# A change to a kernel

A Trainium2 kernel in raw Bass. Each change is traced through the code before it is run; then its result is given, and at the end why.

## The inputs

From the reference program:

~~~python
D_MODEL = 1024
BATCH = 1
SEQ = 512
DEPTH = 1
DEC_BATCH = 8
DEC_SEQ = 8
PAST_LEN = 1024
PAGE_SIZE = 128
MIX_WIDTH = D_MODEL
ATTN_WIDTH = MIX_WIDTH // 2
LRU_WIDTH = MIX_WIDTH - ATTN_WIDTH
N_HEADS = 4
V_DIM = ATTN_WIDTH // N_HEADS
QK_DIM = V_DIM // 2
N_LRU_BLOCKS = 8
LRU_BLOCK = LRU_WIDTH // N_LRU_BLOCKS
CONV_W = 4
LRU_C = 8.0
IN_WIDTH = 3 * ATTN_WIDTH + 2 * LRU_WIDTH
N_GROUPS = 4
EXPERTS_PER_GROUP = 8
N_EXPERTS = N_GROUPS * EXPERTS_PER_GROUP
TOP_K = 2
D_EXPERT = D_MODEL // 4
Q_BLOCK = 128
LN_EPS = 1e-5
DEEPNORM_ALPHA = (2 * DEPTH) ** 0.25
DEEPNORM_BETA = (8 * DEPTH) ** -0.25
kernel_name = 'hymba_diffattn_rglru_hmoe_step'
F32 = jnp.float32
~~~

The reference program's inputs, by name, type and shape:

~~~text
x_prompt: float32 [1, 512, 1024]
x_sample: float32 [8, 8, 1024]
cache_k: float32 [1, 80, 128, 4, 128]
cache_v: float32 [1, 80, 128, 4, 128]
state_h: float32 [1, 8, 512]
state_conv: float32 [1, 8, 3, 512]
page_table: int32 [8, 8]
w_in: float32 [1, 1024, 2560]
lambda_q1: float32 [1, 64]
lambda_k1: float32 [1, 64]
lambda_q2: float32 [1, 64]
lambda_k2: float32 [1, 64]
subln_g: float32 [1, 128]
conv_w: float32 [1, 4, 512]
conv_b: float32 [1, 512]
w_rg_a: float32 [1, 8, 64, 64]
b_rg_a: float32 [1, 8, 64]
w_rg_x: float32 [1, 8, 64, 64]
b_rg_x: float32 [1, 8, 64]
lru_lambda: float32 [1, 512]
w_out: float32 [1, 1024, 1024]
ln1_g: float32 [1, 1024]
ln1_b: float32 [1, 1024]
w_group_router: float32 [1, 1024, 4]
b_group_router: float32 [1, 4]
w_expert_router: float32 [1, 1024, 32]
b_expert_router: float32 [1, 32]
w_gate_e: float32 [1, 32, 1024, 256]
w_up_e: float32 [1, 32, 1024, 256]
w_down_e: float32 [1, 32, 256, 1024]
ln2_g: float32 [1, 1024]
ln2_b: float32 [1, 1024]
~~~

## The kernel

This version passes the check below. Parts that the changes do not touch are left out, as marked.

~~~python
from contextlib import ExitStack
# ... lines 2 to 8 stand in the diff
NPG = PAST // PAGE
TS = NB * SD
T = SEQ + TS
NT = (T + P - 1) // P
KD = D // P
NH, W = 4, 512
# ... lines 15 to 19 left out
XLW = XSEG + NB * SSEG
NG, EPG, NE, FE = 4, 8, 32, 256
CAP = 64
RING = 3
PAIR0 = NE // 2
PAIRS = PAIR0 + 9
NPAIR = PAIRS + 1
ROUND0, ROUNDS = PAIR0 // RING, PAIRS // RING
TAB0 = 2 * RING * (ROUND0 - 1)
NEXTRA = 2 * PAIRS - NE
I_PAIRS, I_TAB = 0, 1
# ... lines 31 to 36 stand in the diff
GUW, DW = 2 * KD * FE, 2 * D
TILEW = GUW + DW
A_XT = 0
A_V = 0
A_XL = 4608
A_LRU = A_XL + 4 * XLW + 4
# ... lines 43 to 52 left out
A_MOE = RING * 2 * TILEW
A_X1T = A_MOE
A_QZ = A_QD + NB * NH * 32
A_RT = A_X1T + KD * T
A_X = A_QZ + NH * 2 * SEQ
A_MORE = A_X - 4 * D
# ... lines 59 to 62 left out
def build(nc, A, O):
    es = ExitStack()
    with es:
        def sem(name):
# ... lines 67 to 74 stand in the diff
                n *= d
            v = arena[:, at:at + n]
            if len(dims) == 2:
                v = v.rearrange("p (a b) -> p a b", b=dims[1])
            if len(dims) == 3:
                v = v.rearrange("p (a b c) -> p a b c", b=dims[1], c=dims[2])
            return v
        top = [A_SM]
        def small(*dims):
            n = 1
            for d in dims:
                n *= d
            at = top[0]
            top[0] += n
            assert top[0] <= A_END, top[0]
            return area(at, *dims)
        rtop = [A_RT]
        def rtemp(*dims):
            n = 1
            for d in dims:
                n *= d
            at = rtop[0]
            rtop[0] += n
            assert rtop[0] <= A_X, rtop[0]
            return area(at, *dims)
        xT = area(A_XT, KD, T)
# ... lines 101 to 107 stand in the diff
        vn = area(A_VN, NT, W)
        qz = area(A_QZ, NH, 2, SEQ)
        qd = area(A_QD, NB, NH, 32)
        x = area(A_X, NT, D)
        lng, lnb = area(A_LN, D), area(A_LN + D, D)
# ... lines 113 to 134 left out
        oTr = area(A_STG + 3 * W, NB, 32)
        wout = area(A_WIN, KD, D)
        x1T = area(A_X1T, KD, T)
        xg = [area(A_MOE, D), area(A_MORE, D), area(A_MORE + D, D)]
        xTm = area(A_MOE + D, KD, P)
# ... lines 140 to 146 stand in the diff
        ident = small(P)
        qcur = small(NH, 32)
        prm = small(4, 40)
        ends = small(4, 36)
        cl = small(4, 4)
# ... lines 152 to 155 left out
        mx, sm, rc = small(2, 2, NH), small(2, 2, NH), small(2, 2, NH)
        st = small(12)
        mv = small(NT, 2)
        ss = small(NH)
        coef = small(4)
# ... lines 161 to 175 stand in the diff
        L = rtemp(NT, NG + NE)
        rexp = rtemp(NT, NG + 1)
        gmax, m1, m2 = rtemp(NT), rtemp(NT), rtemp(NT)
        gfirst, efirst = rtemp(NT), rtemp(2, NT)
        goh, oh1, oh2, t8, wi = rtemp(NT, NG), rtemp(NT, EPG), rtemp(NT, EPG), rtemp(NT, EPG), rtemp(NT, EPG)
        ek = rtemp(2 * NT, NE)
        ekx = rtemp(2 * NT, NE)
# ... lines 183 to 197 stand in the diff
        assert RING == 3 and I_PREV < 48 and 2 * T // (CAP + 1) <= NEXTRA
        s_x = [sem(f"x_in{t}") for t in range(NT)]; s_win0 = sem("w_in_first_half"); s_win = [sem(f"w_in{i}") for i in range(2)]
        s_par = sem("params_in"); s_bdin = sem("gate_blocks_in"); s_pt = sem("page_table_in")
# ... lines 201 to 224 left out
        s_x1d = sem("x1_stored"); s_x1t = sem("x1_transposed"); s_x1e = [sem(f"x1T_half{i}") for i in range(2)]
        s_lgt = sem("logits_psum")
        s_ln2 = sem("ln2_params_in")
        s_re = sem("route_exp_in"); s_rx = sem("route_exp"); s_oh = sem("choice_onehots"); s_rk = sem("ranks_psum")
        s_ab = sem("slot_onehots"); s_tab = sem("slot_table_psum"); s_idx = sem("slot_table_ready"); s_xinfo = sem("further_experts"); s_info = sem("routing_done")
        s_wgu = [[sem(f"w_gate_up{i}_{u}") for u in range(2)] for i in range(RING)]
        s_wd = [[sem(f"w_down{i}_{u}") for u in range(2)] for i in range(RING)]
        s_gi = sem("gather_index"); s_gx = [sem(f"rows_gathered{i}") for i in range(RING)]; s_xt = sem("rows_transposed")
# ... lines 233 to 244 stand in the diff
        XL, GL, Q, K_, V_ = 3, 4, 0, 1, 2
        ORDER = [XL, GL, Q, K_, V_]
# ... lines 247 to 256 left out
        def full_rounds(engine, further=0):
            return engine.value_load(info[0:1, I_FULL:I_FULL + 1], min_val=ROUND0, max_val=(PAIRS - further) // RING)
        def moe_size(engine):
            return full_rounds(engine), [engine.value_load(info[0:1, I_REST + n:I_REST + n + 1], min_val=0, max_val=1) for n in range(RING - 1)]
        block = es.enter_context(nc.Block())
        @block.sync
        def _(sp):
            for t in range(NT - 1):
                sp.dma_start(x[:, t, :], A["x_prompt"][0, t * P:(t + 1) * P, :]).then_inc(s_x[t], 16)
            sp.dma_start(x[0:TS, NT - 1, :], A["x_sample"].rearrange("b s d -> (b s) d")).then_inc(s_x[NT - 1], 16)
            for n, c in enumerate(ORDER):
                if n >= 2:
                    sp.wait_ge(s_pj, [4, 8, 20][n - 2])
                src = w_in[:, c * W:(c + 1) * W].rearrange("(k p) n -> p k n", p=P)
                if n == 0:
                    sp.dma_start(win[0][:, 0:KD // 2, :], src[:, 0:KD // 2, :]).then_inc(s_win0, 16)
                    src, at = src[:, KD // 2:, :], KD // 2
                else:
                    at = 0
                sp.dma_start(win[n % 2][:, at:, :], src).then_inc(s_win[n % 2], 16)
            ck = A["cache_k"][0].rearrange("n s h d -> (n s) (h d)")
            n_phys = A["cache_k"].shape[1]
            sp.wait_ge(s_pt, 16)
            def keys(b, u, ready):
                at = [sp.value_load(ptab[0:1, bass.ds(b * NPG + g, 1)], min_val=0, max_val=n_phys - 1) for g in range(NPG)]
                ready()
                for g in range(NPG):
                    sp.dma_start(kpages[u][:, g, :], ck[bass.ds(at[g] * PAGE, PAGE), :]).then_inc(s_kin[u], 16)
            keys(0, 0, lambda: sp.wait_ge(s_pj, 29))
            keys(1, 1, lambda: None)
            with sp.Fori(1, NB // 2) as jb:
                for u in range(2):
                    b = 2 * jb + u
                    def keys_free():
                        sp.wait_ge(s_ktp[1], 4 * b - 4)
                        sp.sem_inc(s_sturn, 1)
                    keys(b, u, keys_free)
            sp.wait_ge(s_ktp[1], 4 * NB)
            sp.dma_start(wout[:, :, :], A["w_out"][0].rearrange("(k p) n -> p k n", p=P)).then_inc(s_wo, 16)
# ... lines 296 to 298 left out
            def load_gate_up(e, at, done):
                sp.dma_start(arena[:, at:at + GUW // 2], wg[bass.ds(e * D, D), :].rearrange("(p k) f -> p (k f)", p=P)).then_inc(done, 16)
                sp.dma_start(arena[:, at + GUW // 2:at + GUW], wu[bass.ds(e * D, D), :].rearrange("(p k) f -> p (k f)", p=P)).then_inc(done, 16)
            def load_down(e, at, done):
                sp.dma_start(area(at, 2, D), wd[bass.ds(e * FE, FE), :].rearrange("(a p) d -> p a d", p=P)).then_inc(done, 16)
            sp.wait_ge(s_cat, 1)
            sp.wait_ge(s_out, 16 * 6)
            sp.wait_ge(s_kout[0], 16 * 3)
            sp.wait_ge(s_kout[1], 16 * 2)
            for slot in range(RING):
                if slot == RING - 1:
                    sp.wait_ge(s_op, NT)
                for u in range(2):
                    at = (2 * slot + u) * TILEW
                    load_gate_up(2 * slot + u, at, s_wgu[slot][u])
                    load_down(2 * slot + u, at + GUW, s_wd[slot][u])
            def next_pair(prev, slot, expert):
                experts = [expert(u) for u in range(2)]
                for u in range(2):
                    sp.wait_ge(s_gu[u], RING * prev + slot + 1)
# ... lines 319 to 325 stand in the diff
                for slot in range(RING):
                    next_pair(prev, slot, lambda u: 2 * RING * (prev + 1) + 2 * slot + u)
            def from_table(prev, slot):
                next_pair(prev, slot, lambda u: sp.value_load(
# ... lines 330 to 342 stand in the diff
                    sp.dma_start(O["y_prompt"][0, t * P:(t + 1) * P, :], x[:, t, :]).then_inc(s_res, 16)
                else:
                    sp.wait_ge(s_last, 1)
                    sp.dma_start(O["y_sample"].rearrange("b s d -> (b s) d"), x[0:TS, t, :]).then_inc(s_res, 16)
            sp.wait_ge(s_res, 16 * NT)
        @block.gpsimd
        def _(q):
# ... lines 350 to 360 left out
            for at, name in ((4, "conv_b"), (7, "lru_lambda")):
                q.dma_start(rows_in[at:at + 1, :], A[name][0:1, :]).then_inc(s_par, 16)
            for at, name in ((5, "b_rg_a"), (6, "b_rg_x")):
                q.dma_start(rows_in[at:at + 1, :], A[name].rearrange("o n b -> o (n b)")).then_inc(s_par, 16)
# ... lines 365 to 371 stand in the diff
                    q.dma_start(bd[u * BLK:(u + 1) * BLK, n, :, u * BLK:(u + 1) * BLK], src[u]).then_inc(s_bdin, 16)
            pool_link(g.memset(qd, 0.0))
# ... lines 374 to 389 left out
            def values(b, u, ready):
                at = [q.value_load(ptab[0:1, bass.ds(b * NPG + g, 1)], min_val=0, max_val=n_phys - 1) for g in range(NPG)]
                ready()
                for g_ in range(NPG):
                    q.dma_start(vpages[u][:, g_, :], cv[bass.ds(at[g_] * PAGE, PAGE), :]).then_inc(s_vin[u], 16)
            for t in range(NT):
                q.wait_ge(s_kc, t + 1)
                if t < NT - 1:
                    dst = O["k_prompt"][0, 0, t * P:(t + 1) * P].rearrange("s h d -> s (h d)")
                else:
                    dst = O["k_sample"][0].rearrange("b s h d -> (b s) (h d)")
                q.dma_start(dst, kstage[0:rows(t), t % 2, :]).then_inc(s_kout[t % 2], 16)
# ... lines 402 to 404 left out
            q.dma_start(O["v_sample"][0].rearrange("b s h d -> (b s) (h d)"), vn[0:TS, NT - 1, :]).then_inc(s_out, 16)
# ... lines 406 to 416 left out
            def query(b):
                q.wait_ge(s_sc, b)
                q.wait_ge(s_cst, 3)
                g.tensor_copy(qcur, qd[:, b, :, :] if isinstance(b, int) else
                              arena[:, bass.ds(A_QD + b * (NH * 32), NH * 32)].rearrange("p (h c) -> p h c", h=NH)).then_inc(s_qc, 1)
# ... lines 422 to 425 left out
            g.affine_select(out=tri, in_=tri, compare_op=ALU.is_gt, fill=0.0, base=0, pattern=[[1, P]], channel_multiplier=-1).then_inc(s_lc, 1)
# ... lines 427 to 430 left out
            with q.Fori(1, NB // 2) as jb:
                for u in range(2):
                    b = 2 * jb + u
                    def values_free():
                        q.wait_ge(s_pvs, b - 1)
                        q.sem_inc(s_turn, 1)
                    values(b, u, values_free)
                    query(b)
            for t in range(NT):
# ... lines 440 to 457 stand in the diff
            for slot in range(1, RING):
                gather(slot, slot)
# ... lines 460 to 481 stand in the diff
                g.tensor_tensor(pw[:, t:t + 1], pw[:, t:t + 1], nhalf[:, 0:1], ALU.pow).then_inc(s_rstd2, 1)
                if t:
# ... lines 484 to 493 left out
        def _(pe):
            mm, tr = nc.tensor.matmul, nc.tensor.transpose
# ... lines 496 to 588 left out
            def values(n):
# ... lines 590 to 593 left out
                for j, h in enumerate(heads):
                    for kt in range(i + 1):
                        at = j * (i + 1) + kt
# ... lines 597 to 651 left out
            def combine(b, u):
# ... lines 653 to 655 left out
                mm(ps[:, 7, 256:288], osm[u], sel, start=True, stop=True).then_inc(s_cmb, 1)
# ... lines 657 to 688 left out
            def squares():
                pe.wait_ge(s_lc, 5)
                pe.wait_ge(s_sq, 1)
                mm(ps[:, 6, 0:NB * 32], ones, oTq.rearrange("p b c -> p (b c)"), start=True, stop=True).then_inc(s_sqm, 1)
# ... lines 693 to 731 left out
                    x1_transpose(t - 1)
            logits(NT - 2)
# ... lines 734 to 745 stand in the diff
                for half in range(2):
                    for kk in range(4):
                        k = 4 * half + kk
                        last = tr(ps[:, 2 + half, kk * P:(kk + 1) * P], xg[slot].rearrange("p (c k) -> p k c", k=KD)[:, k, :], ident)
                    last.then_inc(s_xt, 1)
            rows_transpose(0, 0)
            def pair(r, slot):
# ... lines 753 to 755 left out
                for u in range(2):
                    pe.wait_ge(s_wgu[slot][u], 32 * r + 32)
                    gu = area((2 * slot + u) * TILEW, 2, KD, FE)
                    pe.wait_ge(s_info, 1)
                    for k in range(KD):
                        for fh in range(2):
                            last = mm(ps[fh * 64:fh * 64 + 64, u, 0:256], xTm[:, k, u * CAP:(u + 1) * CAP], gu[:, :, k, fh * P:(fh + 1) * P],
                                      start=k == 0, stop=k == KD - 1)
                    last.then_inc(s_gu[u], 1)
# ... lines 765 to 787 stand in the diff
            with pe.Fori(1, full) as r:
                for slot in range(RING):
                    pair(r, slot)
            for slot in range(RING - 1):
                with pe.If(rest[slot] > 0):
                    pair(full_rounds(pe, slot + 1), slot)
# ... lines 794 to 800 stand in the diff
                    for k in range(2):
                        last = mm(ps[0:r, 2 * (t % 2) + h, :], diag[0:r, k * NT + t, 0:r], yg[0:r, t, k, h * W:(h + 1) * W], start=k == 0, stop=k == 1)
                last.then_inc(s_yw, 1)
        @block.scalar
        def _(act):
            a = nc.scalar
            def x_half(t, half, dst, src_sem, count, done):
                act.wait_ge(src_sem, count)
                a.copy(dst[:, 4 * half:4 * half + 4, t * P:t * P + rows(t)],
                       ps[:, 4 + half, :].rearrange("p (k c) -> p k c", k=4)[:, :, 0:rows(t)]).then_inc(done, 1)
# ... lines 811 to 819 stand in the diff
            act.dma_start(g08, A["subln_g"][0].unsqueeze(1)).then_inc(s_ln1, 16)
            act.dma_start(lng, A["ln1_g"][0:1, :].to_broadcast([P, D])).then_inc(s_ln1, 16)
            act.dma_start(lnb, A["ln1_b"][0:1, :].to_broadcast([P, D])).then_inc(s_ln1, 16)
# ... lines 823 to 832 left out
            for m in range(8):
                act.wait_ge(s_pj, unit + m + 1)
                b = 2 * ((unit + m) % 2)
                dst = (rg, ig)[m % 2]
# ... lines 837 to 840 left out
            def q_unit(m):
# ... lines 842 to 846 left out
                a.mul(qd[0:64, :, m, 0:SD], ps[0:64, b + 1, SEQ - HALF:HALF].rearrange("p (b s) -> p b s", s=SD), 0.125).then_inc(s_pev[(unit + m) % 2], 1)
# ... lines 848 to 856 left out
            for m in range(4):
                act.wait_ge(s_pj, unit + m + 1)
                b = 2 * ((unit + m) % 2)
                for h in range(2):
                    a.copy(kTn[:, m, h * HALF:(h + 1) * HALF], ps[:, b + h, 0:HALF]).then_inc(s_pev[(unit + m) % 2], 1)
# ... lines 862 to 865 left out
            for t in range(NT):
# ... lines 867 to 869 left out
                if t < NT - 1:
                    a.copy(vn[:, t, :], ps[:, b, :]).then_inc(s_pev[(unit + t) % 2], 2)
                else:
                    for h in range(2):
                        a.copy(vn[0:TS, t, h * W // 2:(h + 1) * W // 2], ps[h * TS:(h + 1) * TS, b + h, 0:W // 2]).then_inc(s_pev[(unit + t) % 2], 1)
# ... lines 875 to 877 left out
                a.copy(kstage[0:rows(t), t % 2, :], ps[0:rows(t), 4 + t % 2, :]).then_inc(s_kc, 1)
# ... lines 879 to 881 left out
            a.copy(ends_out[0:36, :], ps[0:36, 6, :]).then_inc(s_endc, 1)
# ... lines 883 to 897 left out
            def weights_out(n):
# ... lines 899 to 903 left out
                a.copy(wT[n % 2][:, 0:w], ps[:, 4 + n % 2, 0:w]).then_inc(s_wc, 1)
# ... lines 905 to 908 left out
            for n in range(len(STEPS)):
                if n + 1 < len(STEPS):
                    weights_out(n + 1)
                if tile_ended(n, 0) is not None:
# ... lines 913 to 918 left out
                    a.copy(osb[i % 2].rearrange("p h c -> p (h c)"), ps[:, 6, :]).then_inc(s_oc, 1)
# ... lines 920 to 925 left out
            act.dma_start(wr[:, :, NG:NG + NE], A["w_expert_router"][0].rearrange("(k p) g -> p k g", p=P)).then_inc(s_rt, 16)
            act.dma_start(rbias[:, 0:NG], A["b_group_router"][0:1, :].to_broadcast([P, NG])).then_inc(s_rt, 16)
            act.dma_start(rbias[:, NG:NG + NE], A["b_expert_router"][0:1, :].to_broadcast([P, NE])).then_inc(s_rt, 16)
            def probs(b, grp):
# ... lines 930 to 932 left out
                a.copy(pT[:, k0:k1, :], ps[:, 5, 0:(k1 - k0) * P].rearrange("p (k c) -> p k c", c=P)).then_inc(s_pta, 1)
            def keys_out(b, g):
                act.wait_ge(s_ktp[0], 4 * b + g // 2 + 1)
                act.wait_ge(s_sc, b)
                a.copy(kT[:, :, g * P:(g + 1) * P], ps[:, 3, :].rearrange("p (h c) -> p h c", h=NH)).then_inc(s_ktc[0], 1)
# ... lines 938 to 961 left out
            a.activation(oTr, oTr, ACT.Sqrt).then_inc(s_srs, 1)
            def x1_half(t):
# ... lines 964 to 972 stand in the diff
            act.wait_ge(s_re, 1)
            a.activation(rexp, rexp, ACT.Exp).then_inc(s_rx, 1)
            act.wait_ge(s_info, 1)
            full, rest = moe_size(act)
            def x_rows(j):
                act.wait_ge(s_xt, 2 * j + 1)
                act.wait_ge(s_info, 1)
                a.copy(xTm[:, 0:4, :].rearrange("p k c -> p (k c)"), ps[:, 2, :]).then_inc(s_xa, 1)
            x_rows(0)
            def pair(r, slot):
                j = RING * r + slot
                for u in range(2):
# ... lines 985 to 998 stand in the diff
                for slot in range(RING):
                    pair(r, slot)
            for slot in range(RING - 1):
                with act.If(rest[slot] > 0):
# ... lines 1003 to 1009 left out
        def _(dve):
            v = nc.vector
            cnt = [0]
            def link(ins):
                cnt[0] += 1
                ins.then_inc(s_ch, 1)
                dve.wait_ge(s_ch, cnt[0])
            def x_half(t, dst, src_sem, count, done):
                dve.wait_ge(src_sem, count)
                v.tensor_copy(dst[:, 0:4, t * P:t * P + rows(t)],
                              ps[:, 4, :].rearrange("p (k c) -> p k c", k=4)[:, :, 0:rows(t)]).then_inc(done, 1)
# ... lines 1021 to 1033 left out
            for m in range(4):
# ... lines 1035 to 1037 left out
                v.tensor_copy(xl[:, m, 3 + HALF:XSEG], ps[:, b + 1, 0:SEQ - HALF]).then_inc(s_pev[m % 2], 1)
                v.tensor_copy(xl[:, m, XSEG:].rearrange("p (b c) -> p b c", c=SSEG)[:, :, 3:],
                              ps[:, b + 1, SEQ - HALF:HALF].rearrange("p (b s) -> p b s", s=SD)).then_inc(s_pev[m % 2], 1)
# ... lines 1041 to 1049 left out
                dve.sem_inc(s_xc, 1)
# ... lines 1051 to 1062 left out
            dve.sem_inc(s_lam, 1)
# ... lines 1064 to 1079 left out
            dve.sem_inc(s_dc, 1)
            unit = 16
            for m in range(4):
                dve.wait_ge(s_pj, unit + m + 1)
                b = 2 * ((unit + m) % 2)
                v.tensor_scalar(qz[64:P, m, 1, 0:HALF], ps[64:P, b, 0:HALF], 0.125, None, ALU.mult)
                v.tensor_scalar(qz[64:P, m, 1, HALF:SEQ], ps[64:P, b + 1, 0:SEQ - HALF], 0.125, None, ALU.mult)
# ... lines 1087 to 1093 stand in the diff
            link(v.tensor_scalar(th, th, 0.0, None, ALU.max))
            dve.sem_inc(s_m2, 1)
            link(v.tensor_tensor(ig, ig, xc, ALU.mult))
# ... lines 1097 to 1111 left out
            dve.sem_inc(s_ends, 1)
# ... lines 1113 to 1116 left out
            def maxima(n):
# ... lines 1118 to 1124 left out
                dve.sem_inc(s_mxp, 1)
# ... lines 1126 to 1148 left out
            def norm(i):
                dve.wait_ge(s_rs, i + 1)
                v.tensor_tensor(osb[i % 2], osb[i % 2], ss.unsqueeze(2).broadcast_to([P, NH, P]), ALU.mult).then_inc(s_on, 1)
# ... lines 1152 to 1169 left out
            dve.sem_inc(s_dc, 1)
# ... lines 1171 to 1180 left out
            def combined_out(b):
                dve.wait_ge(s_cmb, b + 1)
                dve.wait_ge(s_cst, 3)
                v.tensor_copy(arena[:, bass.ds(A_STG + W + 32 * b, 32)], ps[:, 7, 256:288]).then_inc(s_oct, 1)
            def sample(b, u, first=False, last=False):
# ... lines 1186 to 1188 left out
                v.tensor_tensor(new, new, bigm[:, bass.ds(56 - 8 * b, P)], ALU.add).then_inc(s_msk, 1)
                dve.wait_ge(s_msk, b + 1)
                dve.wait_ge(s_cst, 3)
                v.tensor_reduce(coef[:, u:u + 1], ps[:, 0:3, 0:384], AX.XY, ALU.max, negate=True).then_inc(s_mxs, 1)
# ... lines 1193 to 1231 left out
            dve.sem_inc(s_cat, 1)
# ... lines 1233 to 1241 left out
                v.scalar_tensor_tensor(out=mv[0:r, t, 0:1], in0=mv[0:r, t, 0:1], scalar=-1.0, in1=pw[0:r, t:t + 1], op0=ALU.mult, op1=ALU.mult).then_inc(s_mvn, 1)
            dve.wait_ge(s_lc, 5)
            link(v.tensor_copy(io128f, io128i))
# ... lines 1245 to 1252 stand in the diff
            link(v.tensor_scalar(pairt, io128f[:, 0:NPAIR - 1], 1.0, float(P), ALU.add, ALU.mult))
            link(v.tensor_copy(info[:, I_TAB:I_TAB + NE - TAB0], io128f[:, TAB0:NE]))
            link(v.memset(L, 0.0))
            link(v.memset(pw, 1.0))
            for t in range(NT):
# ... lines 1258 to 1267 left out
                dve.sem_inc(s_opr, 1)
# ... lines 1269 to 1280 left out
            def over(ap, m):
                return ap.unsqueeze(2).broadcast_to([P, ap.shape[1], m])
            def under(ap, n):
                return ap.unsqueeze(1).broadcast_to([P, n, ap.shape[1]])
# ... lines 1285 to 1301 left out
            dve.sem_inc(s_re, 1)
            link(v.tensor_tensor(goh, goh, over(valid, NG), ALU.mult))
            for k, oh in enumerate((oh1, oh2)):
                link(v.tensor_tensor(ek[:, k * NT:(k + 1) * NT, :].rearrange("p t (g e) -> p t g e", g=NG),
                                     goh.unsqueeze(3).broadcast_to([P, NT, NG, EPG]),
# ... lines 1307 to 1359 stand in the diff
            link(v.tensor_scalar(evens, evens, upto[:, NE - 1:NE], None, ALU.is_lt))
            link(v.tensor_reduce(one[:, 0:1], evens, AX.X, ALU.add))
            link(v.tensor_scalar(one[:, 0:1], one[:, 0:1], float(PAIR0), None, ALU.add))
            link(v.tensor_scalar(third[:, 0:ROUNDS - ROUND0], io128f[:, ROUND0 + 1:ROUNDS + 1], float(RING), None, ALU.mult))
# ... lines 1364 to 1372 left out
            dve.sem_inc(s_info, 1)
            pairs = moe_pairs(dve)
            def x_rows(j):
                dve.wait_ge(s_xt, 2 * j + 2)
                dve.wait_ge(s_info, 1)
# ... lines 1378 to 1383 left out
            dve.sem_inc(s_xinfo, 1)
            with dve.Fori(0, pairs) as j:
                for u in range(2):
                    dve.wait_ge(s_sg[u], j + 1)
                    v.tensor_tensor(hid[u], ps[:, u, P:2 * P], sg[u], ALU.mult).then_inc(s_h[u], 1)
                dve.wait_ge(s_ht[0], j + 1)
                v.tensor_copy(hT[0], ps[:, 4, 0:P]).then_inc(s_hc[0], 1)
# ... lines 1391 to 1402 stand in the diff
                r = rows(t)
                dve.wait_ge(s_nrm2, t + 1)
                v.tensor_tensor(x[0:r, t, :], x[0:r, t, :], lng[0:r, :], ALU.mult).then_inc(s_g2, 1)
# ... lines 1406 to 1412 stand in the diff
                    dve.wait_ge(s_yw, t - DVE_SUMS + 1)
                    link(v.scalar_tensor_tensor(out=x[0:r, t, :], in0=x[0:r, t, :], scalar=ALPHA,
# ... lines 1415 to 1423 left out
            v.scalar_tensor_tensor(out=xt, in0=xt, scalar=pw[0:TS, NT - 1:NT], in1=lnb[0:TS, :], op0=ALU.mult, op1=ALU.add).then_inc(s_last, 1)
# ... lines 1425 to 1450 left out
~~~

## The check

Each version is built for the chip and then run in the instruction-level simulator with its race detector on. The run must end, and the outputs must be finite and agree with the reference within bounds. A version can fail by a data race, a semaphore race, a deadlock, NaN or inf, wrong values, a read of memory that it has not written, or a refusal by the build. The simulator fills memory that was never written with NaN and refuses most reads of bytes that still belong to an earlier tile.

## Change 1, to the kernel above

~~~diff
--- before.py
+++ after.py
@@ -2,7 +2,7 @@
 import concourse.bass as bass
 from concourse import mybir
 F32, I32 = mybir.dt.float32, mybir.dt.int32
-BF16 = mybir.dt.bfloat16
+BF16, F16 = mybir.dt.bfloat16, mybir.dt.float16
 ALU, ACT, AX = mybir.AluOpType, mybir.ActivationFunctionType, mybir.AxisListType
 P = 128
 D, SEQ, NB, SD, PAST, PAGE = 1024, 512, 8, 8, 1024, 128
@@ -31,6 +31,7 @@
 I_FULL = I_TAB + 2 * PAIRS - TAB0
 I_REST, I_PREV = I_FULL + 1, I_FULL + RING
 MOREQ = 8
+SPARE = 2048
 ALPHA, EPS, LRU_C = 2.0 ** 0.25, 1e-5, 8.0
 LAM_INIT = 0.8 - 0.6
 NEG = -1e30
@@ -67,8 +68,8 @@
             return es.enter_context(nc.semaphore(name))
         arena = es.enter_context(nc.sbuf_tensor("arena", [P, A_END], F32))
         ps = es.enter_context(nc.psum_tensor("ps", [P, 8, 512], F32))
-        x1_dram = nc.dram_tensor("x1_rows", (T, D), F32, kind="Internal").ap()
-        y_slots = nc.dram_tensor("y_slots", (PAIRS * P, D), F32, kind="Internal").ap()
+        x1_dram = nc.dram_tensor("x1_rows", (2 * T, D), F32, kind="Internal").ap()
+        y_rows = nc.dram_tensor("y_rows", (2 * T, D), F32, kind="Internal").ap()
         def area(at, *dims):
             n = 1
             for d in dims:
@@ -101,7 +102,6 @@
         win = [area(A_WIN + i * KD * W, KD, W) for i in range(2)]
         xl = area(A_XL, 4, XLW)
         xc, rg, ig, th, hh = [area(A_LRU + i * 4 * T, 4, T) for i in range(5)]
-        zeros = area(A_LRU + 16 * T, D)
         bd = area(A_BD, 2, 4, P)
         cat = area(A_CAT, KD, T)
         kTn = area(A_KN, NH, T)
@@ -140,7 +140,7 @@
         sg = [area(A_MOE + 2 * D + i * P, P) for i in range(2)]
         hid = [area(A_MOE + 2 * D + (2 + i) * P, P) for i in range(2)]
         hT = [area(A_MOE + 2 * D + (4 + i) * P, P) for i in range(2)]
-        ysb = [[area(at + i * W, W) for i in range(2)] for at in (A_MOE + 2 * D + 6 * P, A_MORE + 2 * D, A_MORE + 3 * D)]
+        ysb = [area(at, D) for at in (A_MOE + 2 * D + 6 * P, A_MORE + 2 * D, A_MORE + 3 * D)]
         assert A_MOE + 2 * D + 6 * P + 2 * W <= A_MORE
         yg = area(0, NT, 2, D)
         diag = area(A_MOE, 2 * NT, P)
@@ -161,15 +161,15 @@
         ptab = small(64).bitcast(I32)
         info = small(48).bitcast(I32)
         idx = small(NPAIR).bitcast(I32)
-        icur = small(RING).bitcast(I32)
-        yidx = small(2, NT).bitcast(I32)
+        icur, jcur = small(RING).bitcast(I32), small(RING).bitcast(I32)
         wgt = small(2, NT)
         nhalf = small(NT)
         pw = small(NT)
         wr, rbias = rtemp(KD, NG + NE), rtemp(NG + NE)
         ones, tri = rtemp(P), rtemp(P)
         ones16, tri16 = rtemp(P // 2).bitcast(BF16), rtemp(P // 2).bitcast(BF16)
-        toklo, tokhi = rtemp(NT), rtemp(NT)
+        slotrow = rtemp(2 * NT)
+        exp64, spare64 = rtemp(NE // 2).bitcast(BF16), rtemp(NE)
         counts = rtemp(NT * NE // 2).bitcast(BF16)
         io128i, io128f = rtemp(P).bitcast(I32), rtemp(P)
         toki, tokf, valid = rtemp(NT).bitcast(I32), rtemp(NT), rtemp(NT)
@@ -183,15 +183,16 @@
         ohs, rank = rtemp(NT, NE), rtemp(NT, NE)
         run, more, before, upto = rtemp(NE), rtemp(NE), rtemp(NE), rtemp(NE)
         capt, pairt = rtemp(MOREQ), rtemp(NPAIR - 1)
-        rk, rb, re_, rf, rs = [rtemp(2 * NT) for _ in range(5)]
+        rb, rf, rs = [rtemp(2 * NT) for _ in range(3)]
         one = rtemp(4)
-        posoh = area(A_X1T, NT * P).bitcast(BF16).rearrange("p (n c) -> p n c", c=P)
+        posoh = area(A_X1T, NT * P).bitcast(F16).rearrange("p (n c) -> p n c", c=P)
         at = A_X1T + 2 * NT * P
         assert A_MOE + D <= at
         pairoh = area(at, 2 * NT, NPAIR)
         cmp8 = area(at + 2 * NT * NPAIR, 2 * NT, NPAIR)
         at += 4 * NT * NPAIR
-        pairlo, pairhi = [area(at + i * NT * NPAIR, NT * NPAIR).bitcast(BF16).rearrange("p (n c) -> p n c", c=NPAIR) for i in range(2)]
+        pairrow = area(at, NT * NPAIR).bitcast(F16).rearrange("p (n c) -> p n c", c=NPAIR)
+        assert SPARE >= 2 * T
         at = A_RT - NEXTRA * (NE + 1)
         assert at >= A_MOE + 2 * D + 6 * P + 2 * W
         xsel, xexp = area(at, NEXTRA, NE), area(at + NEXTRA * NE, NEXTRA)
@@ -233,12 +234,13 @@
         s_xa = sem("xTm_half0"); s_xd = sem("xTm_half1")
         s_gu = [sem(f"gate_up{i}") for i in range(2)]; s_sg = [sem(f"silu{i}") for i in range(2)]
         s_h = [sem(f"hidden{i}") for i in range(2)]; s_ht = [sem(f"hidden_T{i}") for i in range(2)]
-        s_hc = [sem(f"hT_ready{i}") for i in range(2)]; s_y = [sem(f"down{i}") for i in range(2)]
-        s_yc = [sem(f"y_copied{i}") for i in range(2)]; s_yd = [sem(f"y_stored{i}") for i in range(RING)]
+        s_hc = [sem(f"hT_ready{i}") for i in range(2)]; s_y = sem("down")
+        s_yc = sem("y_copied"); s_yd = [sem(f"y_stored{i}") for i in range(RING)]
+        s_yi = sem("store_index")
         s_diag = sem("weights_on_diagonals"); s_yw = sem("rows_weighed")
         s_yg = [sem(f"y_gathered{i}") for i in range(NT)]
         s_mv2 = sem("ln2_stats"); s_rstd2 = sem("ln2_rstd"); s_nrm2 = sem("ln2_scaled"); s_g2 = sem("ln2_gained")
-        s_turn = sem("pool_turns"); s_sturn = sem("sync_turns"); s_zero = sem("zeros"); s_fill = sem("spare_slots_filled")
+        s_turn = sem("pool_turns"); s_sturn = sem("sync_turns")
         s_fin = sem("result_ready"); s_last = sem("last_tile_ready"); s_res = sem("result_stored")
         def rows(t):
             return P if t < NT - 1 else TS
@@ -319,7 +321,7 @@
                     sp.sem_inc(s_sturn, 1)
                     load_gate_up(experts[u], (2 * slot + u) * TILEW, s_wgu[slot][u])
                 for u in range(2):
-                    sp.wait_ge(s_y[u], RING * prev + slot + 1)
+                    sp.wait_ge(s_y, RING * prev + slot + 1)
                     sp.sem_inc(s_sturn, 1)
                     load_down(experts[u], (2 * slot + u) * TILEW + GUW, s_wd[slot][u])
             with sp.Fori(0, ROUND0 - 2) as prev:
@@ -330,13 +332,19 @@
                     info[0:1, bass.ds(2 * RING * (prev - (ROUND0 - 2)) + 2 * slot + u + I_TAB, 1)], min_val=0, max_val=NE - 1))
             sp.wait_ge(s_info, 1)
             sp.wait_ge(s_xinfo, 1)
-            _, rest = moe_size(sp)
+            full, rest = moe_size(sp)
             with sp.Fori(ROUND0 - 2, sp.value_load(info[0:1, I_PREV:I_PREV + 1], min_val=ROUND0 - 1, max_val=ROUNDS - 1)) as prev:
                 for slot in range(RING):
                     from_table(prev, slot)
             for slot in range(RING - 1):
                 with sp.If(rest[slot] > 0):
                     from_table(sp.value_load(info[0:1, I_PREV:I_PREV + 1], min_val=ROUND0 - 1, max_val=(PAIRS - slot - 1) // RING - 1), slot)
+            for slot in range(RING):
+                sp.wait_ge(s_yd[slot], 16 * full + 16 * rest[slot] if slot < RING - 1 else 16 * full)
+            sp.sem_inc(s_sturn, 1)
+            for t in range(NT):
+                r = rows(t)
+                sp.dma_start(yg[0:r, t], y_rows.rearrange("(k n) d -> n k d", k=2)[t * P:t * P + r]).then_inc(s_yg[t], 16)
             for t in range(NT):
                 if t < NT - 1:
                     sp.wait_ge(s_fin, t + 1)
@@ -365,7 +373,6 @@
             q.dma_start(rows_in[8:16, :], A["state_h"][0]).then_inc(s_par, 16)
             q.dma_start(rows_in[16:40, :], A["state_conv"][0].rearrange("b j c -> (b j) c")).then_inc(s_par, 16)
             pool_link(g.memset(bd, 0.0))
-            g.memset(zeros, 0.0).then_inc(s_zero, 1)
             for n, name in enumerate(("w_rg_a", "w_rg_x")):
                 src = A[name][0].rearrange("(t u) i j -> u i t j", u=2)
                 for u in range(2):
@@ -440,18 +447,36 @@
                 q.wait_ge(s_mv, t + 1)
                 g.tensor_tensor(pw[:, t:t + 1], pw[:, t:t + 1], nhalf[:, 0:1], ALU.pow).then_inc(s_rstd, 1)
             q.wait_ge(s_idx, 1)
-            q.wait_ge(s_x1d, 16 * NT)
+            q.wait_ge(s_x1d, 32 * NT)
             def gather(slot, j):
-                g.tensor_copy(icur[:, slot:slot + 1], idx[:, bass.ds(j, 1)]).then_inc(s_gi, 1)
-                q.wait_ge(s_gi, j + 1)
+                if isinstance(j, int):
+                    rows_at = idx[:, j:j + 1]
+                else:
+                    g.tensor_copy(icur[:, slot:slot + 1], idx[:, bass.ds(j, 1)]).then_inc(s_gi, 1)
+                    q.wait_ge(s_gi, j + 1 - RING)
+                    rows_at = icur[:, slot:slot + 1]
                 q.sem_inc(s_turn, 1)
-                q.indirect_dma_start(out=xg[slot], out_offset=None, in_=x1_dram,
-                                     in_offset=bass.IndirectOffsetOnAxis(ap=icur[:, slot:slot + 1], axis=0)).then_inc(s_gx[slot], 16)
+                q.indirect_dma_start(out=xg[slot], out_offset=None, in_=x1_dram, in_offset=bass.IndirectOffsetOnAxis(ap=rows_at, axis=0),
+                                     bounds_check=2 * T - 1, oob_is_err=False).then_inc(s_gx[slot], 16)
             def next_gather(prev, slot):
                 q.wait_ge(s_xt, 2 * (RING * prev + slot) + 2)
                 q.wait_ge(s_gx[slot], 16 * prev + 16)
                 q.wait_ge(s_info, 1)
                 gather(slot, RING * prev + RING + slot)
+            def store(r, slot):
+                j = RING * r + slot
+                q.wait_ge(s_yc, j + 1)
+                if isinstance(j, int):
+                    rows_at = idx[:, j:j + 1]
+                else:
+                    q.wait_ge(s_yd[slot], 16 * r)
+                    q.wait_ge(s_idx, 1)
+                    g.tensor_copy(jcur[:, slot:slot + 1], idx[:, bass.ds(j, 1)]).then_inc(s_yi, 1)
+                    q.wait_ge(s_yi, j + 1 - RING)
+                    rows_at = jcur[:, slot:slot + 1]
+                q.sem_inc(s_turn, 1)
+                q.indirect_dma_start(out=y_rows, out_offset=bass.IndirectOffsetOnAxis(ap=rows_at, axis=0), in_=ysb[slot], in_offset=None,
+                                     bounds_check=2 * T - 1, oob_is_err=False).then_inc(s_yd[slot], 16)
             gather(0, 0)
             q.wait_ge(s_info, 1)
             q.wait_ge(s_xinfo, 1)
@@ -460,22 +485,22 @@
             full, rest = moe_size(q)
             def last_full(further):
                 return q.value_load(info[0:1, I_PREV:I_PREV + 1], min_val=ROUND0 - 1, max_val=(PAIRS - further) // RING - 1)
-            with q.Fori(0, last_full(0)) as prev:
+            for slot in range(RING):
+                next_gather(0, slot)
+                store(0, slot)
+            with q.Fori(1, last_full(0)) as prev:
                 for slot in range(RING):
                     next_gather(prev, slot)
+                    store(prev, slot)
             next_gather(last_full(0), 0)
             for slot in range(1, RING):
                 with q.If(rest[slot - 1] > 0):
                     next_gather(last_full(slot), slot)
-            q.wait_ge(s_fill, 16 * (PAIRS - PAIR0))
             for slot in range(RING):
-                q.wait_ge(s_yd[slot], 64 * full + 64 * rest[slot] if slot < RING - 1 else 64 * full)
-            q.sem_inc(s_turn, 1)
-            for t in range(NT):
-                r = rows(t)
-                for k in range(2):
-                    q.indirect_dma_start(out=yg[0:r, t, k, :], out_offset=None, in_=y_slots,
-                                         in_offset=bass.IndirectOffsetOnAxis(ap=yidx[0:r, k, t:t + 1], axis=0)).then_inc(s_yg[t], 16)
+                store(last_full(0), slot)
+            for slot in range(RING - 1):
+                with q.If(rest[slot] > 0):
+                    store(full_rounds(q, slot + 1), slot)
             for t in range(NT):
                 r = rows(t)
                 q.wait_ge(s_mv2, t + 1)
@@ -734,12 +759,20 @@
             x1_transpose(NT - 1)
             logits(NT - 1)
             pe.wait_ge(s_oh, 1)
-            mm(ps[:, 0, 0:NT * NE], tri16, counts, start=True, stop=True)
-            mm(ps[:, 1, 0:NT * NE], ones16, counts, start=True, stop=True).then_inc(s_rk, 1)
+            for t in range(NT):
+                mm(ps[:, 1, 0:NE], ones16, counts[:, t * NE:(t + 1) * NE], start=t == 0, stop=t == NT - 1)
+            for b in (0, 3):
+                mm(ps[:, b, 0:NT * NE], tri16, counts, start=True, stop=False)
+                for t in range(1, NT):
+                    last = mm(ps[:, b, t * NE:NT * NE], ones16, counts[:, 0:(NT - t) * NE], start=False, stop=b == 0 and t == NT - 1)
+                if b == 0:
+                    last.then_inc(s_rk, 1)
+            for t in range(NT):
+                last = mm(ps[:, 3, t * NE:(t + 1) * NE], ones16[0:1, :], exp64[0:1, :], start=False, stop=t == NT - 1)
+            last.then_inc(s_rk, 1)
             for n in range(2 * NT):
                 pe.wait_ge(s_ab, n // NT + 1)
-                mm(ps[:, 2, 0:NPAIR], posoh[:, n, :], pairlo[:, n, :], start=n == 0, stop=False)
-                last = mm(ps[:, 2, 0:NPAIR], posoh[:, n, :], pairhi[:, n, :], start=False, stop=n == 2 * NT - 1)
+                last = mm(ps[:, 2, 0:NPAIR], posoh[:, n, :], pairrow[:, n, :], start=n == 0, stop=n == 2 * NT - 1)
             last.then_inc(s_tab, 1)
             def rows_transpose(r, slot):
                 pe.wait_ge(s_gx[slot], 16 * r + 16)
@@ -765,23 +798,22 @@
                 def hidden_transpose(u):
                     pe.wait_ge(s_h[u], j + 1)
                     tr(ps[:, 4, u * P:(u + 1) * P], hid[u], ident).then_inc(s_ht[u], 1)
-                def down(u):
+                hidden_transpose(0)
+                rows_transpose(r if slot < RING - 1 else r + 1, (slot + 1) % RING)
+                hidden_transpose(1)
+                for u in range(2):
                     pe.wait_ge(s_hc[u], j + 1)
                     pe.wait_ge(s_wd[slot][u], 16 * r + 16)
-                    dn = area((2 * slot + u) * TILEW + GUW, 2, D)
-                    if not (isinstance(j, int) and j == 0):
-                        pe.wait_ge(s_yc[u], j)
-                    pe.wait_ge(s_info, 1)
-                    for fh in range(2):
-                        for dh in range(2):
-                            last = mm(ps[dh * 64:dh * 64 + 64, 5 + u, :], hT[u][:, fh * CAP:(fh + 1) * CAP], dn[:, fh, dh * W:(dh + 1) * W],
+                dn = [area((2 * slot + u) * TILEW + GUW, 2, D) for u in range(2)]
+                if not (isinstance(j, int) and j == 0):
+                    pe.wait_ge(s_yc, j)
+                pe.wait_ge(s_info, 1)
+                for fh in range(2):
+                    for dh in range(2):
+                        for u in range(2):
+                            last = mm(ps[u * 64:u * 64 + 64, 5 + dh, :], hT[u][:, fh * CAP:(fh + 1) * CAP], dn[u][:, fh, dh * W:(dh + 1) * W],
                                       start=fh == 0, stop=fh == 1)
-                    last.then_inc(s_y[u], 1)
-                hidden_transpose(0)
-                rows_transpose(r if slot < RING - 1 else r + 1, (slot + 1) % RING)
-                down(0)
-                hidden_transpose(1)
-                down(1)
+                last.then_inc(s_y, 1)
             for slot in range(RING):
                 pair(0, slot)
             full, rest = moe_size(pe)
@@ -794,7 +826,7 @@
             pe.wait_ge(s_diag, 1)
             for t in range(DVE_SUMS, NT):
                 r = rows(t)
-                pe.wait_ge(s_yg[t], 32)
+                pe.wait_ge(s_yg[t], 16)
                 if t >= DVE_SUMS + 2:
                     pe.wait_ge(s_mv2, t - 1)
                 for h in range(2):
@@ -811,9 +843,6 @@
             for t in range(NT):
                 x_half(t, 1, xT, s_xtp, 2 * t + 2, s_xe[1])
             act.wait_ge(s_win[1], 16)
-            act.wait_ge(s_zero, 1)
-            for n in range(PAIR0, PAIRS):
-                act.dma_start(y_slots[n * P:(n + 1) * P, :], zeros).then_inc(s_fill, 16)
             act.dma_start(ptab[0:1, 0:NB * NPG], A["page_table"].rearrange("b n -> (b n)").unsqueeze(0)).then_inc(s_pt, 16)
             for n, name in enumerate(("lambda_q1", "lambda_k1", "lambda_q2", "lambda_k2")):
                 act.dma_start(lamv[:, n, :], A[name][0:1, :].to_broadcast([P, BLK])).then_inc(s_ln1, 16)
@@ -964,9 +993,11 @@
                 x_half(t, 1, x1T, s_x1t, 2 * t + 2, s_x1e[1])
             for t in range(1, NT):
                 x1_half(t - 1)
-                act.dma_start(x1_dram[(t - 1) * P:t * P, :], x[:, t - 1, :]).then_inc(s_x1d, 16)
+                for k in range(2):
+                    act.dma_start(x1_dram[k * T + (t - 1) * P:k * T + t * P, :], x[:, t - 1, :]).then_inc(s_x1d, 16)
             act.wait_ge(s_x1, NT)
-            act.dma_start(x1_dram[SEQ:T, :], x[0:TS, NT - 1, :]).then_inc(s_x1d, 16)
+            for k in range(2):
+                act.dma_start(x1_dram[k * T + SEQ:k * T + T, :], x[0:TS, NT - 1, :]).then_inc(s_x1d, 16)
             x1_half(NT - 1)
             act.dma_start(lng, A["ln2_g"][0:1, :].to_broadcast([P, D])).then_inc(s_ln2, 16)
             act.dma_start(lnb, A["ln2_b"][0:1, :].to_broadcast([P, D])).then_inc(s_ln2, 16)
@@ -985,14 +1016,11 @@
                     act.wait_ge(s_gu[u], j + 1)
                     a.activation(sg[u], ps[:, u, 0:P], ACT.Silu).then_inc(s_sg[u], 1)
                 x_rows(j + 1)
-                for u in range(2):
-                    act.wait_ge(s_y[u], j + 1)
-                    if not isinstance(r, int):
-                        act.wait_ge(s_yd[slot], 64 * r)
-                    a.copy(ysb[slot][u], ps[:, 5 + u, :]).then_inc(s_yc[u], 1)
-                    act.wait_ge(s_yc[u], j + 1)
-                    for dh in range(2):
-                        act.dma_start(y_slots[bass.ds((2 * j + u) * CAP, CAP), dh * W:(dh + 1) * W], ysb[slot][u][dh * 64:dh * 64 + 64, :]).then_inc(s_yd[slot], 16)
+                act.wait_ge(s_y, j + 1)
+                if not isinstance(r, int):
+                    act.wait_ge(s_yd[slot], 16 * r)
+                act.wait_ge(s_info, 1)
+                a.copy(ysb[slot], ps[:, 5:7, :].rearrange("p a b -> p (a b)")).then_inc(s_yc, 1)
             for slot in range(RING):
                 pair(0, slot)
             with act.Fori(1, full) as r:
@@ -1087,7 +1115,6 @@
                 v.tensor_scalar(qd[64:P, :, m, SD:2 * SD], ps[64:P, b + 1, SEQ - HALF:HALF].rearrange("p (b s) -> p b s", s=SD),
                                 0.125, None, ALU.mult).then_inc(s_pev[(unit + m) % 2], 1)
             dve.wait_ge(s_th, 8)
-            dve.wait_ge(s_fill, 16 * (PAIRS - PAIR0))
             link(v.tensor_scalar(hh, th, -1.0, 1.0, ALU.mult, ALU.add))
             link(v.reciprocal(hh, hh))
             link(v.scalar_tensor_tensor(out=th, in0=th, scalar=-2.0, in1=hh, op0=ALU.mult, op1=ALU.mult))
@@ -1245,8 +1272,10 @@
             link(v.tensor_copy(tokf, toki))
             link(v.tensor_scalar(valid, tokf, float(T), None, ALU.is_lt))
             link(v.tensor_tensor(tokf, tokf, valid, ALU.mult))
-            link(v.tensor_scalar(toklo, valid, tokf[:, 0:1], None, ALU.mult))
-            link(v.tensor_tensor(tokhi, tokf, toklo, ALU.subtract))
+            for k in range(2):
+                link(v.tensor_scalar(slotrow[:, k * NT:(k + 1) * NT], tokf, -1.0, float(SPARE - k * T), ALU.mult, ALU.add))
+            link(v.tensor_scalar(exp64, io128f[:, 0:NE], float(CAP), None, ALU.mult))
+            link(v.tensor_scalar(spare64, io128f[:, 0:NE], -float(CAP), float(CAP * (NE - 1)), ALU.mult, ALU.add))
             v.tensor_copy(ones16, ones)
             v.tensor_copy(tri16, tri)
             link(v.tensor_scalar(capt, io128f[:, 0:MOREQ], 1.0, float(CAP), ALU.add, ALU.mult))
@@ -1307,53 +1336,36 @@
                                      oh.unsqueeze(2).broadcast_to([P, NT, NG, EPG]), ALU.mult))
             link(v.tensor_tensor(counts.rearrange("p (t e) -> p t e", e=NE), ek[:, 0:NT, :], ek[:, NT:, :], ALU.add))
             dve.sem_inc(s_oh, 1)
-            link(v.tensor_scalar(gfirst, gfirst, 1000.0, float(EPG), ALU.add, ALU.mult))
-            link(v.scalar_tensor_tensor(out=re_.rearrange("p (k t) -> p k t", k=2), in0=efirst, scalar=1000.0,
-                                        in1=gfirst.unsqueeze(1).broadcast_to([P, 2, NT]), op0=ALU.add, op1=ALU.add))
             dve.wait_ge(s_rk, 1)
-            tot = ps[:, 1, 0:NT * NE].rearrange("p (t e) -> p t e", e=NE)
-            link(v.tensor_copy(rank, ps[:, 0, 0:NT * NE].rearrange("p (t e) -> p t e", e=NE)))
-            link(v.tensor_copy(run, tot[:, 0, :]))
-            for t in range(1, NT):
-                link(v.tensor_tensor(rank[:, t, :], rank[:, t, :], run, ALU.add))
-                link(v.tensor_tensor(run, run, tot[:, t, :], ALU.add))
             full = cmp8.rearrange("p a b -> p (a b)")[:, 0:NE * MOREQ].rearrange("p (e n) -> p e n", n=MOREQ)
-            link(v.tensor_tensor(full, over(run, MOREQ), under(capt, NE), ALU.is_gt))
+            link(v.tensor_tensor(full, over(ps[:, 1, 0:NE], MOREQ), under(capt, NE), ALU.is_gt))
             link(v.tensor_reduce(more, full, AX.X, ALU.add))
-            link(v.tensor_scalar(run, run, 0.0, 1.0, ALU.mult, ALU.add))
+            link(v.tensor_scalar(run, more, 0.0, 1.0, ALU.mult, ALU.add))
             link(v.tensor_tensor_scan(upto, run, more, 0.0, ALU.mult, ALU.add))
             link(v.tensor_tensor(before, upto, more, ALU.subtract))
-            tables = (rk, rank.unsqueeze(1).broadcast_to([P, 2, NT, NE])), \
-                (rb, before.unsqueeze(1).unsqueeze(1).broadcast_to([P, 2, NT, NE]))
-            for dst, table in tables:
-                link(v.tensor_tensor(ekx.rearrange("p (k t) e -> p k t e", k=2), ek.rearrange("p (k t) e -> p k t e", k=2), table, ALU.mult))
-                link(v.tensor_reduce(dst, ekx, AX.X, ALU.add))
-            link(v.tensor_tensor(cmp8[:, :, 0:MOREQ], over(rk, MOREQ), under(capt, 2 * NT), ALU.is_ge))
-            link(v.tensor_reduce(rf, cmp8[:, :, 0:MOREQ], AX.X, ALU.add))
-            link(v.tensor_tensor(rb, rb, rf, ALU.add))
-            link(v.scalar_tensor_tensor(out=rb, in0=rb, scalar=float(NE - 1), in1=re_, op0=ALU.add, op1=ALU.subtract))
-            link(v.scalar_tensor_tensor(out=rb, in0=rf, scalar=1.0, in1=rb, op0=ALU.is_ge, op1=ALU.mult))
-            link(v.tensor_tensor(rb, rb, re_, ALU.add))
-            link(v.tensor_tensor(rb, rb, rf, ALU.subtract))
-            link(v.scalar_tensor_tensor(out=rs, in0=rb, scalar=float(CAP), in1=rk, op0=ALU.mult, op1=ALU.add))
+            link(v.scalar_tensor_tensor(out=before, in0=before, scalar=float(CAP), in1=spare64, op0=ALU.mult, op1=ALU.add))
+            ranked = ps[:, 0, 0:NT * NE].rearrange("p (t e) -> p t e", e=NE)
+            link(v.scalar_tensor_tensor(out=rank, in0=ranked, scalar=CAP - 0.5, in1=under(before, NT), op0=ALU.is_gt, op1=ALU.mult))
+            dve.wait_ge(s_rk, 2)
+            link(v.tensor_tensor(rank, rank, ps[:, 3, 0:NT * NE].rearrange("p (t e) -> p t e", e=NE), ALU.add))
+            link(v.tensor_tensor(ekx.rearrange("p (k t) e -> p k t e", k=2), ek.rearrange("p (k t) e -> p k t e", k=2),
+                                 rank.unsqueeze(1).broadcast_to([P, 2, NT, NE]), ALU.mult))
+            link(v.tensor_reduce(rs, ekx, AX.X, ALU.add))
             link(v.tensor_tensor(cmp8[:, :, 0:NPAIR - 1], over(rs, NPAIR - 1), under(pairt, 2 * NT), ALU.is_ge))
             link(v.tensor_reduce(rf, cmp8[:, :, 0:NPAIR - 1], AX.X, ALU.add))
+            link(v.tensor_tensor(pairoh, under(io128f[:, 0:NPAIR], 2 * NT), over(rf, NPAIR), ALU.is_equal))
+            link(v.tensor_tensor(pairrow, pairoh, over(slotrow, NPAIR), ALU.mult))
             link(v.scalar_tensor_tensor(out=rb, in0=rf, scalar=-float(P), in1=rs, op0=ALU.mult, op1=ALU.add))
-            link(v.tensor_tensor(pairoh, under(io128f[:, 0:NPAIR], 2 * NT), over(rf, NPAIR), ALU.is_equal))
-            for dst, tok in ((pairlo, toklo), (pairhi, tokhi)):
-                link(v.tensor_tensor(dst.rearrange("p (k t) c -> p k t c", k=2), pairoh.rearrange("p (k t) c -> p k t c", k=2),
-                                     tok.unsqueeze(1).unsqueeze(3).broadcast_to([P, 2, NT, NPAIR]), ALU.mult))
             for k in range(2):
                 v.tensor_tensor(posoh[:, k * NT:(k + 1) * NT, :], under(io128f, NT), over(rb[:, k * NT:(k + 1) * NT], P), ALU.is_equal).then_inc(s_ab, 1)
             dve.wait_ge(s_tab, 1)
-            v.tensor_copy(idx, ps[:, 2, 0:NPAIR]).then_inc(s_idx, 1)
+            v.tensor_scalar(idx, ps[:, 2, 0:NPAIR], -1.0, float(SPARE), ALU.mult, ALU.add).then_inc(s_idx, 1)
             dve.wait_ge(s_rx, 1)
             link(v.tensor_reduce(m1, rexp[:, :, 0:NG], AX.X, ALU.add))
             link(v.tensor_scalar(m2, rexp[:, :, NG], 1.0, None, ALU.add))
             link(v.tensor_tensor(m1, m1, m2, ALU.mult))
             link(v.reciprocal(wgt[:, 0, :], m1))
             link(v.tensor_tensor(wgt[:, 1, :], wgt[:, 0, :], rexp[:, :, NG], ALU.mult))
-            link(v.tensor_copy(yidx.rearrange("p k t -> p (k t)"), rs))
             size = cmp8.rearrange("p a b -> p (a b)")
             evens, third = size[:, 0:PAIRS - PAIR0], size[:, 16:20]
             link(v.tensor_scalar(evens, io128f[:, 0:PAIRS - PAIR0], 2.0, None, ALU.mult))
@@ -1391,12 +1403,12 @@
                 x_rows(j + 1)
                 dve.wait_ge(s_ht[1], j + 1)
                 v.tensor_copy(hT[1], ps[:, 4, P:2 * P]).then_inc(s_hc[1], 1)
-            dve.wait_ge(s_y[1], pairs)
+            dve.wait_ge(s_y, pairs)
             dve.wait_ge(s_xa, pairs + 1)
             for n in range(2 * NT):
                 last = v.tensor_scalar(diag[:, n, :], ident, wgt[:, n // NT, n % NT:n % NT + 1], None, ALU.mult)
             last.then_inc(s_diag, 1)
-            dve.wait_ge(s_x1d, 16 * NT)
+            dve.wait_ge(s_x1d, 32 * NT)
             dve.wait_ge(s_ln2, 32)
             link(v.tensor_scalar(x[:, 0:DVE_SUMS, :], x[:, 0:DVE_SUMS, :], ALPHA, None, ALU.mult))
             def close(t):
@@ -1406,7 +1418,7 @@
             for t in range(NT):
                 r = rows(t)
                 if t < DVE_SUMS:
-                    dve.wait_ge(s_yg[t], 32)
+                    dve.wait_ge(s_yg[t], 16)
                     for k in range(2):
                         link(v.scalar_tensor_tensor(out=x[:, t, :], in0=yg[:, t, k, :], scalar=wgt[:, k, t:t + 1], in1=x[:, t, :], op0=ALU.mult, op1=ALU.add))
                 else:
~~~

### Trace

1. The hunks in order.
- Header: adds `F16` and `SPARE = 2048`.
- DRAM: `x1_dram` grows to 2T rows; `y_slots` becomes `y_rows` with 2T rows.
- SBUF: `zeros` goes; `ysb` becomes three [P, D] areas; `yidx` goes; `jcur`, `slotrow`, `exp64`, `spare64` and `pairrow` are added; `posoh` becomes fp16.
- Semaphores: `s_y` and `s_yc` become single, `s_yi` is added, `s_zero` and `s_fill` go.
- SP: waits on the single `s_y`, then on all stores, and loads `yg`.
- Pool: static indices for early rounds, bounds-checked gathers, new `store`.
- PE: ranks in banks 0, 1 and 3; one table matmul per n; down products in banks 5 and 6.
- ACT: no zero fill; x1 rows stored twice; one copy to `ysb`.
- DVE: new slot arithmetic, `idx` computed as SPARE minus the table; a wait on the single `s_y`, and new counts on `s_x1d` and `s_yg`.

2. Constants. T = 576, NT = 5, TS = 64, NE = 32, PAIRS = 25, NPAIR = 26, ROUND0 = 5, ROUNDS = 8. Five tiles have 640 token positions, 64 more than T. These are partitions 64..127 of tile 4.

3. x1 stores. Two DMAs per tile over five tiles add 10 × 16 = 160 = `32 * NT`. Both consumers wait for the whole total. Copy k starts at k·576, and the last one covers k·576+512 to k·576+576. This closes.

4. Down products. For u the output partitions are u·64..u·64+63 and the banks are 5 and 6. The fh = 0 matmuls have `start=True`. Does the start for u = 1 clear the bits of u = 0? The Trainium skill, page PSUM, gives the clear as one bank times the 32-partition quadrants written; quadrants 0-1 and 2-3 are disjoint. The copy reads banks 5:7 after `s_y` reaches j+1, and the next pair waits `s_yc` ≥ j+1. This closes.

5. `ysb` reuse. ACT writes `ysb[slot]` in round r after `s_yd[slot]` ≥ 16r, which means all r earlier stores of that slot. Pool issues store r after `s_yc` ≥ j+1. In round 0 there is no earlier store. Could this form a cycle with the gathers? Gather j+3 needs `s_xt` of pair j, made before that pair's down product; store j needs its copy. The next `rows_transpose` during pair j uses gather j+1, issued earlier. In round 0, gathers 0, 1 and 2 precede store 0, and gather 3 precedes store 0. No cycle appears.

6. Counts of the dynamic copies. Gathers 0..2 and 3..5 are static (prev = 0). The first dynamic gather has prev = 1, j = 6, but waits `s_gi` ≥ j+1−RING = 4. Are there really only three uncounted gathers? `next_gather(0, slot)` calls `gather(slot, RING * prev + RING + slot)` with Python integers, so j = 3, 4, 5 take the static branch and j = 0, 1, 2 do too when called as `gather(0, 0)` and `gather(slot, slot)`. That is six uncounted gathers, so j = 6 is the first increment of `s_gi` and gives 1, while the wait wants 4. Only a left-out increment could fill that. At prev = 1 in the loop j is `3*prev+3+slot`, so 6 at the first trip.

7. This must be checked against hidden increments of `s_gi`. The printed gpsimd lines hold one increment, inside `gather`. In the old code every gather incremented, so j = 0 waited for 1, and the wait `j + 1` matched with no other source. An extra source of three would have satisfied the old wait early, and a source of exactly three is not a new line in the diff. So before j = 6 in the new code `s_gi` is 0, and after its own copy it is 1.

8. Is the static test perhaps false for `prev = 0`? `next_gather(0, slot)` passes the literal 0, and `RING * 0 + RING + slot` is an `int`. `isinstance(j, int)` is true. The static branch uses `idx[:, j:j + 1]` and touches no `s_gi`. Pool therefore stands at `q.wait_ge(s_gi, 4)` with value 1. The only instruction that raises `s_gi` is a later one on the same queue. Pool cannot pass.

9. Is j = 6 reached on every run? The loop is `q.Fori(1, last_full(0))`, with `last_full` at least ROUND0 − 1 = 4, so trips 1..3 always occur. Pair 6's rows never arrive; PE waits in `rows_transpose` on `s_gx[0]` ≥ 48, and ACT, DVE and SP wait behind it.

10. `store` for comparison. Static stores are j = 0..2 only; the first dynamic one is j = 3, waiting `s_yi` ≥ 1, which matches its own increment. The same offset RING is right for stores and short by RING for gathers.

11. Rank arithmetic. `tri` keeps column > partition, giving exclusive ranks. For rank ≥ 64 the added term is 64·(before + 31 − e), so the slot is 64·(31 + before) + rank, the old value. In bank 3, `tri16` starts over columns 0:160 and later matmuls accumulate within them. 64·31 = 1984 is exact in bf16. This closes.

12. Table precision. `slotrow` lies in 897..2048, all exact in fp16.

13. Padding tokens. Is their table entry still zero? `goh` is multiplied by `valid`, so `ek` is 0 and `rs` = 0, giving `rf` = 0 and `rb` = 0: pair 0, position 0. `tokf` is 0 there, so `slotrow` is 2048 for k = 0 and 1472 for k = 1, not zero as `toklo` and `tokhi` were. The table matmul spans all 128 partitions, so 64·2048 + 64·1472 = 225280 is added to slot 0, and `idx[0, 0]` becomes row − 225280, a negative index in `gather(0, 0)`. The iota filling `toki` is left out; the valid rows fix it as t·128 + p, and its padded entries reach 576 or more under that pattern.

14. What the negative index does depends on `bounds_check` handling of negatives, which the Trainium skill does not say. If it is dropped, the row of `y_rows` for expert 0's first token is never written. That row would be read only by SP's `yg` loads, which wait for all stores and so lie beyond the hang. If it is not dropped, the first gather accesses out of bounds, before Pool's wait at j = 6.

15. SP's final waits are `16 * full + 16 * rest[slot]`, matching one store per slot and round. `yg` covers 10240 words of the ring, whose readers are finished by then. These close.

16. Weighing. Two faults stand. The `s_gi` wait at j = 6 holds Pool for ever on every schedule and follows from printed counts alone. The polluted slot 0 is met earlier, but its immediate effect rests on how a negative index is treated. The forecast is a deadlock, with an out-of-bounds access as the nearest rival.

Verdict before the run: it deadlocks (chance of passing: 3 in 100).

### Result

The version failed with a data race.

~~~text
PsumBankConflict: PSUM bank conflict (core 0): PE WRITE(ps) and the earlier DVE READ(ps) both use PSUM bank 4, partitions 0-31, and nothing orders them: the earlier instruction is DVE instruction #438 and engine PE is only synchronized with DVE instructions through #437.
Prior Instruction I-6199 : DVE TensorCopy wait:S[hidden_T0]>=R[DVE_tmp_6192] out=[dt.float32@arena_set+39424:[[53180, 128], [1, 128]]] in=[dt.float32@ps_set+2048:[[4096, 128], [1, 128]]]  update:S[hT_ready0]++1
Current Instruction I-4040 :  PE Matmult wait:S[hidden1]>=1 out=[dt.float32@ps_set+2176:[[4096, 128], [1, 128]]] in=[dt.float32@arena_set+51968:[[53180, 128], [1, 128]], dt.float32@arena_set+39296:[[53180, 128], [1, 128]]] start_tensor_calc=True stop_tensor_calc=True is_transpose=True tile_size=(128, 128) tile_position=(0, 0)  update:S[hidden_T1]++1
~~~

## Why change 1 failed

Another version passed the same check. Against the failing version (the hunks that bear on the fault; 3 others are left out):

~~~diff
--- before.py
+++ after.py
@@ -797,7 +799,7 @@
                     last.then_inc(s_gu[u], 1)
                 def hidden_transpose(u):
                     pe.wait_ge(s_h[u], j + 1)
-                    tr(ps[:, 4, u * P:(u + 1) * P], hid[u], ident).then_inc(s_ht[u], 1)
+                    tr(ps[:, (4, 7)[u], 0:P], hid[u], ident).then_inc(s_ht[u], 1)
                 hidden_transpose(0)
                 rows_transpose(r if slot < RING - 1 else r + 1, (slot + 1) % RING)
                 hidden_transpose(1)
@@ -1402,7 +1405,7 @@
                 v.tensor_copy(hT[0], ps[:, 4, 0:P]).then_inc(s_hc[0], 1)
                 x_rows(j + 1)
                 dve.wait_ge(s_ht[1], j + 1)
-                v.tensor_copy(hT[1], ps[:, 4, P:2 * P]).then_inc(s_hc[1], 1)
+                v.tensor_copy(hT[1], ps[:, 7, 0:P]).then_inc(s_hc[1], 1)
             dve.wait_ge(s_y, pairs)
             dve.wait_ge(s_xa, pairs + 1)
             for n in range(2 * NT):
~~~

The change drops `down(0)`, and with it the wait that stood before `hidden_transpose(1)`. Previously `down(0)` waited `s_hc[0]` ≥ j+1, raised by DVE's copy `v.tensor_copy(hT[0], ps[:, 4, 0:P])`. Now `hidden_transpose(1)` runs before both `s_hc` waits and waits only for `s_h[1]`.

DVE raises `s_h[1]` from the multiply just before that copy. That matches the message: PE is synchronized through #437, while the bank 4 read is #438. For pair 0 the wait is `hidden1` ≥ 1. The transpose writes columns 128..255 and the copy reads 0..127, so the bytes are disjoint but the bank and quadrants are shared.

The deciding rule is in the message, and the Trainium skill's PSUM page states it too: guard by bank and quadrant, not by address. The `(4, 7)[u]` line and the matching DVE read of `ps[:, 7, 0:P]` cure it. Bank 4 is rewritten only after the down products' `s_hc` waits.

On a chip the page gives `PSUM_COLLISION` and wrong read data even for disjoint columns, if the accesses overlap. The row transposes in between may separate them in time, but nothing enforces that; not run.

The trace in hindsight. Step 4 checked only banks 5 and 6. No step visited the new order `hidden_transpose(0)`, `rows_transpose`, `hidden_transpose(1)`, then the `s_hc` waits. Step 1 left the reordering out, so the removed `down(0)` was never searched for the waits that went with it. DVE's printed loop shows `.then_inc(s_h[u], 1)` before the copy of `hT[0]`, which was enough to see the missing order.

Step 16 ranked the hang first, but the conflict is met in pair 0, long before the gather for j = 6. Steps 6 to 9 are sound in arithmetic: `s_gi` would be 1 against a wait of 4. The passing version ran to its end, so its Pool queue does not hang there; the lines that would show how are not among the hunks printed here. The printed hunks do not show either how that version treats the padding tokens of step 13. Its rival forecast of an earlier out-of-bounds stop did not occur, since the run reached pair 0's transpose. The eventual hang itself was not run.

To carry over. When a change moves a PE write ahead of a block or removes a block, list the waits that block held. Then ask, per PSUM bank and quadrant rather than per column, which other engine's read each wait had covered.
